# Tail of the MLP: last hidden operands, accumulator row loads, and the product order and final norm of the last row pair

A Trainium2 kernel in Tile, reviewed for correctness before it was run.

## The reference

~~~python
import jax, jax.numpy as jnp
from jax import lax
import numpy as np
D_MODEL = 1024
BATCH = 1
SEQ = 1024
DEPTH = 1
D_RG = D_MODEL
RG_BLOCK_W = 256
RG_BLOCKS = D_RG // RG_BLOCK_W
CONV_W = 4
RG_C = 8.0
HG_EXPAND = 128
HG_HEADS = D_MODEL // HG_EXPAND
HG_DK = HG_EXPAND
HG_DV = D_MODEL // HG_HEADS
HG_CHUNK = 32
F_MIN = 1e-30
D_FF = 4 * D_MODEL
NORM_EPS = 1e-6
SPLIT_SIZES = (D_RG, D_RG, HG_HEADS * HG_DK, HG_HEADS * HG_DK, HG_HEADS * HG_DV, HG_HEADS * HG_DV, D_MODEL, D_MODEL)
D_IN = sum(SPLIT_SIZES)
SPLIT_POINTS = tuple(np.cumsum(SPLIT_SIZES)[:-1].tolist())
kernel_name = 'hybrid_rglru_hgrn2_gated_trunk'
def rms_norm(x, gain):
    xf = x.astype(jnp.float32)
    y = xf * lax.rsqrt(jnp.mean(xf * xf, axis=-1, keepdims=True) + NORM_EPS)
    return (y * gain.astype(jnp.float32)).astype(x.dtype)
def causal_depthwise_conv(x, w, b):
    y = lax.conv_general_dilated(
        x, w[:, None, :].astype(x.dtype), window_strides=(1,),
        padding=((CONV_W - 1, 0),), dimension_numbers=('NWC', 'WIO', 'NWC'),
        feature_group_count=x.shape[-1])
    return y + b.astype(x.dtype)
def rg_lru(x, w_r, b_r, w_i, b_i, lam):
    B_, S_, _ = x.shape
    xf = x.astype(jnp.float32)
    xb = xf.reshape(B_, S_, RG_BLOCKS, RG_BLOCK_W)
    r = jax.nn.sigmoid(jnp.einsum('bsnj,njk->bsnk', xb, w_r.astype(jnp.float32)).reshape(B_, S_, D_RG) + b_r.astype(jnp.float32))
    i = jax.nn.sigmoid(jnp.einsum('bsnj,njk->bsnk', xb, w_i.astype(jnp.float32)).reshape(B_, S_, D_RG) + b_i.astype(jnp.float32))
    log_a = -RG_C * r * jax.nn.softplus(-lam.astype(jnp.float32))
    a = jnp.exp(log_a)
    u = jnp.sqrt(jnp.maximum(-jnp.expm1(2.0 * log_a), 0.0)) * (i * xf)
    def combine(left, right):
        a1, b1 = left
        a2, b2 = right
        return a1 * a2, a2 * b1 + b2
    _, h = lax.associative_scan(combine, (a, u), axis=1)
    return h.astype(x.dtype)
def hgrn2_chunkwise(q, k, log_f, v):
    B_, S_, H, DK = q.shape
    DV = v.shape[-1]
    n_chunks = S_ // HG_CHUNK
    def to_chunks(t):
        return t.reshape(B_, n_chunks, HG_CHUNK, H, t.shape[-1]).transpose(1, 0, 3, 2, 4)
    causal = jnp.tril(jnp.ones((HG_CHUNK, HG_CHUNK), dtype=bool))
    def step(state, chunk):
        qc, kc, lfc, vc = chunk
        cum = jnp.cumsum(lfc, axis=2)
        o_inter = jnp.einsum('bhtk,bhkv->bhtv', qc * jnp.exp(cum), state)
        rel = cum[:, :, :, None, :] - cum[:, :, None, :, :]
        decay = jnp.where(causal[:, :, None], jnp.exp(jnp.minimum(rel, 0.0)), 0.0)
        scores = jnp.einsum('bhtsk,bhsk->bhts', qc[:, :, :, None, :] * decay, kc)
        o_intra = jnp.einsum('bhts,bhsv->bhtv', scores, vc)
        last = cum[:, :, -1, :]
        k_to_end = kc * jnp.exp(jnp.minimum(last[:, :, None, :] - cum, 0.0))
        state = jnp.exp(last)[..., None] * state + jnp.einsum('bhsk,bhsv->bhkv', k_to_end, vc)
        return state, o_inter + o_intra
    state0 = jnp.zeros((B_, H, DK, DV), jnp.float32)
    _, o = lax.scan(step, state0, (to_chunks(q), to_chunks(k), to_chunks(log_f), to_chunks(v)))
    return o.transpose(1, 0, 3, 2, 4).reshape(B_, S_, H, DV)
def hybrid_mixer(h, lower_bound, w_in, conv_w, conv_b, w_r, b_r, w_i, b_i, lam, hg_norm, w_out):
    B_, S_, _ = h.shape
    proj = h @ w_in
    xa, ga, q, f, v, g, m_a, m_b = jnp.split(proj, SPLIT_POINTS, axis=-1)
    xa = causal_depthwise_conv(xa, conv_w, conv_b)
    y_a = rg_lru(xa, w_r, b_r, w_i, b_i, lam) * jax.nn.gelu(ga)
    qf = jax.nn.silu(q.astype(jnp.float32)).reshape(B_, S_, HG_HEADS, HG_DK)
    zf = f.astype(jnp.float32).reshape(B_, S_, HG_HEADS, HG_DK)
    lb = lower_bound.reshape(HG_HEADS, HG_DK)
    sig = jax.nn.sigmoid(zf)
    f_gate = lb + (1.0 - lb) * sig
    log_f = jnp.log(jnp.maximum(f_gate, F_MIN))
    kf = (1.0 - lb) * jax.nn.sigmoid(-zf)
    vf = v.astype(jnp.float32).reshape(B_, S_, HG_HEADS, HG_DV)
    o = rms_norm(hgrn2_chunkwise(qf, kf, log_f, vf), hg_norm)
    y_b = o.reshape(B_, S_, HG_HEADS * HG_DV).astype(h.dtype) * jax.nn.silu(g)
    y = jax.nn.sigmoid(m_a) * y_a + jax.nn.sigmoid(m_b) * y_b
    return y @ w_out
def setup_inputs(seed: int = 0) -> dict:
    key = jax.random.key(seed)
    ks = jax.random.split(key, 20)
    f32 = jnp.float32
    nrm = lambda k, shape, scale: jax.random.normal(k, shape, f32) * scale
    a_c = jax.random.uniform(ks[10], (DEPTH, D_RG), f32, minval=0.9, maxval=0.999)
    a0 = a_c ** (1.0 / RG_C)
    lam = jnp.log(a0) - jnp.log1p(-a0)
    return {
        'x': jax.random.normal(ks[0], (BATCH, SEQ, D_MODEL), f32),
        'lb_logits': nrm(ks[1], (DEPTH, HG_HEADS * HG_DK), 0.1),
        'norm_mix': 1.0 + nrm(ks[2], (DEPTH, D_MODEL), 0.02),
        'w_in': nrm(ks[3], (DEPTH, D_MODEL, D_IN), D_MODEL ** -0.5),
        'conv_w': nrm(ks[4], (DEPTH, CONV_W, D_RG), CONV_W ** -0.5),
        'conv_b': nrm(ks[5], (DEPTH, D_RG), 0.02),
        'w_r': nrm(ks[6], (DEPTH, RG_BLOCKS, RG_BLOCK_W, RG_BLOCK_W), RG_BLOCK_W ** -0.5),
        'b_r': nrm(ks[7], (DEPTH, D_RG), 0.02),
        'w_i': nrm(ks[8], (DEPTH, RG_BLOCKS, RG_BLOCK_W, RG_BLOCK_W), RG_BLOCK_W ** -0.5),
        'b_i': nrm(ks[9], (DEPTH, D_RG), 0.02),
        'lam': lam,
        'hg_norm': 1.0 + nrm(ks[11], (DEPTH, HG_DV), 0.02),
        'w_out': nrm(ks[12], (DEPTH, D_MODEL, D_MODEL), D_MODEL ** -0.5),
        'norm_mlp': 1.0 + nrm(ks[13], (DEPTH, D_MODEL), 0.02),
        'w_up': nrm(ks[14], (DEPTH, D_MODEL, D_FF), D_MODEL ** -0.5),
        'w_down': nrm(ks[15], (DEPTH, D_FF, D_MODEL), D_FF ** -0.5),
        'norm_final': 1.0 + nrm(ks[16], (D_MODEL,), 0.02),
    }
def reference(x, lb_logits, norm_mix, w_in, conv_w, conv_b, w_r, b_r, w_i, b_i, lam, hg_norm, w_out, norm_mlp, w_up, w_down, norm_final):
    sm = jax.nn.softmax(lb_logits.astype(jnp.float32), axis=0)
    lower_bounds = jnp.clip(jnp.cumsum(sm, axis=0) - sm[0], 0.0, 1.0)
    for l in range(DEPTH):
        h = rms_norm(x, norm_mix[l])
        x = x + hybrid_mixer(h, lower_bounds[l], w_in[l], conv_w[l], conv_b[l], w_r[l], b_r[l],
                             w_i[l], b_i[l], lam[l], hg_norm[l], w_out[l])
        h = rms_norm(x, norm_mlp[l])
        x = x + jnp.square(jax.nn.relu(h @ w_up[l])) @ w_down[l]
    return rms_norm(x, norm_final)
_drawn_inputs = setup_inputs
def setup_inputs(seed=0):
    import zlib
    import numpy as np
    out = dict(_drawn_inputs(seed))
    spreads = {}
    factors = {'norm_mix': 4.769,
     'b_r': 49.143,
     'b_i': 40.889,
     'hg_norm': 21.941,
     'norm_mlp': 13.672,
     'norm_final': 8.175,
     'conv_b': 4.785}
    for name, (base, spread) in spreads.items():
        noise = np.random.default_rng([zlib.crc32(name.encode()), seed]).standard_normal(out[name].shape)
        drawn = base * np.exp(spread * noise) if base else spread * noise
        out[name] = __import__('jax').numpy.asarray(drawn.astype(out[name].dtype))
    for name, factor in factors.items():
        out[name] = (out[name] * factor).astype(out[name].dtype)
    return out
~~~

## The kernel before

This version passed the check below.

Parts that the change does not touch are left out, as marked.

~~~python
from contextlib import ExitStack
import numpy as np
import concourse.bass as bass
import concourse.tile as tile
from concourse import mybir
from concourse._compat import with_exitstack
from concourse.masks import make_identity
F32 = mybir.dt.float32
F32R = mybir.dt.float32r
U8 = mybir.dt.uint8
AF = mybir.ActivationFunctionType
ALU = mybir.AluOpType
PSUM = bass.MemoryType.PSUM
DRAM = bass.MemoryType.DRAM
P = 128
D = 1024
S = 1024
T = 512
NC = S // T
NPAIR = 4
EPS = 1e-6
F_MIN = 1e-30
GELU_C = 0.7978845608028654
GROUPS = {"xa": 0, "ga": 1, "q": 2, "f": 3, "v": 4, "g": 5, "ma": 6, "mb": 7}
ORDER = ("xa", "q", "f0", "rg", "f1", "v")
GATES = ("g", "mb", "ga", "ma")
N_PAIR_TILES = 9
MIX_TILES = NPAIR * N_PAIR_TILES
OUT_TILES = 8
QUADS = 16
LEVELS = (2, 8)
GO = (26, 5, 3, 1, 1)
GO_FIRST = (16, 5, 2, 1, 2)
GO_SECOND_HALF = (26, 7, 3, 1, 1)
PV_LB, PV_CB, PV_BR, PV_BI, PV_LAM, PV_CW, PV_HG = 0, 8, 16, 24, 32, 40, 72
PV_N = 73
@with_exitstack
def trunk(ctx: ExitStack, tc: tile.TileContext, x, wts, mlp, pv, gains, mask_f, mask_u, out):
    nc = tc.nc
    V, A, G, PE = nc.vector, nc.scalar, nc.gpsimd, nc.tensor
    const = ctx.enter_context(tc.tile_pool(name="const", bufs=1))
    wp = ctx.enter_context(tc.tile_pool(name="wp", bufs=1))
    ps = ctx.enter_context(tc.tile_pool(name="ps", bufs=1, space=PSUM))
    dram = ctx.enter_context(tc.tile_pool(name="dram", bufs=1, space=DRAM))
    def opened(name, **how):
        cm = tc.tile_pool(name=name, bufs=1, reuse_waits="tile", **how)
# ... lines 47 to 49 left out
    def bank(tag, name):
        return ps.tile([P, 512], F32, tag=tag, name=name, bufs={"pj": 4, "sc": 2, "hg": 2}[tag])
# ... lines 52 to 57 left out
    seq = [wts[i] for i in pair_tiles]
    seq += [mlp[2 * QUADS + q, h] for q in range(2) for h in range(2)]
    n_mix = len(seq)
    seq += [wts[MIX_TILES + j] for j in range(OUT_TILES)]
    most = [n_mix]
    ready, made, rests, kept = {}, [0], {}, []
    in_order = [True]
    def keep(ins):
        if in_order[0]:
            tc.keep_in_program_order(ins)
    def split(src, h, lo, behind=None):
        ins = A.copy(h, src)
        keep(ins)
        if behind is not None:
            how = mybir.DependencyInfo(mybir.DependencyClass.NoSync, mybir.DependencyReason.DATA)
            tc.add_manual_dep(ins.ins, behind.ins.name, how, reason="split")
        ins = V.tensor_tensor(out=lo, in0=src, in1=h.bitcast(F32), op=ALU.subtract)
        keep(ins)
        return ins
    def raw_tile(name):
        return wp.tile([P, 1024], F32, tag="raw", name=name, bufs=4)
    def load_w(i):
        raw = raw_tile(f"raw{i}")
        nc.sync.dma_start(raw, seq[i])
        return raw
    def split_w(i, raw):
        if i < n_mix + 3:
            h, lo = (wp.tile([P, 1024], F32R, tag="w", name=f"w{q}{i}", bufs=6) for q in "HL")
        else:
            h, lo = (kept[0].tile([P, 1024], F32R, tag=f"k{q}{i - n_mix}", name=f"w{q}{i}") for q in "HL")
        at = pair_tiles[i] if i < len(pair_tiles) else None
        with tc.high_priority(400):
            if at in rests:
                A.copy(h, raw)
                nc.sync.dma_start(lo.bitcast(F32), rests[at])
                return h, lo
            split(raw, h, lo)
        if at is not None and at in pair_tiles[i + 1 :]:
            rests[at] = dram.tile([P, 1024], F32, tag=f"rest{at}", name=f"rest{at}")
            nc.sync.dma_start(rests[at], lo.bitcast(F32))
        return h, lo
    raws = []
    def fill_w(n):
        while made[0] < min(n, most[0]):
            i = made[0]
            raw = raws.pop(0) if raws else load_w(i)
            ready[made[0]] = split_w(i, raw)
            made[0] += 1
    def get_w(i, ahead=2):
        fill_w(i + ahead + 1)
        return ready.pop(i)
    used = [0]
    def next_w():
        used[0] += 1
        return get_w(used[0] - 1)
    pinned = [False]
    def pin(ins):
        if pinned[0]:
            tc.keep_in_program_order(ins)
    def mm3(o, ah, al, bh, bl, first, last, goes_on=False):
        how = {"skip_group_check": True} if goes_on else {}
        pin(PE.matmul(o, ah, bh, start=first, stop=False, **how))
        pin(PE.matmul(o, ah, bl, start=False, stop=False, **how))
        pin(PE.matmul(o, al, bh, start=False, stop=last, **how))
    ident = const.tile([P, P], F32, tag="ident", name="ident")
    make_identity(nc, ident)
    pvt = const.tile([P, PV_N], F32, tag="pvt", name="pvt")
    eps_t = const.tile([P, 1], F32, tag="eps", name="eps_t")
    G.memset(eps_t, EPS)
    mhalf = const.tile([P, 8], F32, tag="mhalf", name="mhalf")
    G.memset(mhalf, -0.5)
    def gain_tile(i, dma=nc.scalar.dma_start):
        g = const.tile([P, D], F32, tag="gain", name=f"gain{i}", bufs=1)
        dma(g, gains[i : i + 1, :].to_broadcast([P, D]))
        return g
    def norm_rows(xt, xn, gain, name, behind=None, square_behind=None):
        r = const.tile([P, 1], F32, tag="rstd", name=f"rstd_{name}", bufs=4)
        ins = A.activation(xn, xt, AF.Square, scale=D**-0.5, accum_out=r)
        keep(ins)
        if square_behind is not None:
            how = mybir.DependencyInfo(mybir.DependencyClass.NoSync, mybir.DependencyReason.DATA)
            tc.add_manual_dep(ins.ins, square_behind.ins.name, how, reason="rows")
        ins = V.tensor_scalar(r, r, EPS, None, op0=ALU.add)
        keep(ins)
        if behind is not None:
            how = mybir.DependencyInfo(mybir.DependencyClass.NoSync, mybir.DependencyReason.DATA)
            tc.add_manual_dep(ins.ins, behind.ins.name, how, reason="rows")
        keep(G.tensor_tensor(out=r, in0=r, in1=mhalf[:, 0:1], op=ALU.pow))
        keep(V.scalar_tensor_tensor(xn, xt, r[:, 0:1], gain, op0=ALU.mult, op1=ALU.mult))
    def transposed(xn, dst, tt, name):
        for h in range(2):
            pt = bank("hg", f"xT_{name}_{h}")
            for k in range(4):
                pin(PE.transpose(pt[:, k * P : (k + 1) * P], xn[:, (4 * h + k) * P : (4 * h + k + 1) * P], ident))
            cut = slice(tt * P, (tt + 1) * P)
            split(pt.rearrange("p (k t) -> p k t", k=4), dst[0][h][:, :, cut], dst[1][h][:, :, cut])
    hT = []
    for c in range(NC):
# ... lines 156 to 159 left out
    def a2_tile(pool, name):
        return pool.tile([P, 4, T], F32R, tag=name, name=name)
# ... lines 162 to 166 left out
    xt_cm = tc.tile_pool(name="xt", bufs=1, reuse_waits="tile")
    xt_pool = xt_cm.__enter__()
    def tile_x(name):
        return xt_pool.tile([P, D], F32, tag="xt", name=name, bufs=1)
    hd = [dram.tile([P, 4, T], F32, tag=f"hd{p}", name=f"hd{p}") for p in range(NPAIR)]
    od = [dram.tile([P, 4, T], F32, tag=f"od{p}", name=f"od{p}") for p in range(NPAIR)]
    yd = [dram.tile([P, 2, 4, T], F32, tag=f"yd{p}", name=f"yd{p}") for p in range(NPAIR)]
    g2d = dram.tile([P, 4, T], F32, tag="g2d", name="g2d")
    COMBOS = ("t1", "n2", "T3", "T4")
    cd = {o: dram.tile([P, 2, 4, T], F32, tag=f"cd{o}", name=f"cd{o}") for o in COMBOS}
    x2d = [dram.tile([P, D], F32, tag=f"x2_{t}", name=f"x2_{t}") for t in range(8)]
    gain0 = []
    mix = tc.tile_pool(name="mix", bufs=1, reuse_waits="tile")
    m = mix.__enter__()
    def mt(tag, name, shape=(P, T), dt=F32, bufs=1):
        return m.tile(list(shape), dt, tag=tag, name=name, bufs=bufs)
# ... lines 183 to 191 left out
    par = const.tile([P, 8, 8], F32, tag="par", name="par")
# ... lines 193 to 225 left out
    xcar = const.tile([P, 8, 3], F32, tag="xcar", name="xcar")
    G.memset(xcar, 0.0)
    hcar = const.tile([P, 8], F32, tag="hcar", name="hcar")
# ... lines 229 to 232 left out
    X_TAGS = ("v", "h", "on", "xc")
    behind_first = []
    gots = [{} for _ in range(NC * NPAIR)]
    def first_norm():
# ... lines 237 to 251 left out
        gain0.append(const.tile([P, D], F32, tag="gain", name="gain0", bufs=1))
# ... lines 253 to 261 left out
        def squares(tt):
            xn = xns[tt] = mt("f" if tt % 2 == 0 else "tmp", f"xn0{tt}", (P, D))
            r = rs[tt] = const.tile([P, 1], F32, tag="rstd", name=f"rstd_x0{tt}", bufs=4)
            if tt:
                keep(A.activation(xn, xts[tt], AF.Square, scale=D**-0.5, accum_out=r))
            else:
                two = const.tile([P, 2], F32, tag="ossq", name="first_sq", bufs=8)
# ... lines 269 to 271 left out
        def roots(tt):
            r = rs[tt]
            keep(V.tensor_scalar(r, r, EPS, None, op0=ALU.add))
            keep(G.tensor_tensor(out=r, in0=r, in1=mhalf[:, 0:1], op=ALU.pow))
        def scaled(tt):
            for h, cols in enumerate(halves) if tt == 0 else ((0, slice(0, D)),):
                g = gain0[0][:, cols] if tt else spread[h]
# ... lines 279 to 300 left out
        def w_high(i):
            ws[i] = tuple(wp.tile([P, 1024], F32R, tag="w", name=f"w{q}{i}", bufs=6) for q in "HL")
            keep(A.copy(ws[i][0], xraws[i]))
        def w_low(i):
# ... lines 305 to 307 left out
            rests[at] = dram.tile([P, 1024], F32, tag=f"rest{at}", name=f"rest{at}")
            nc.sync.dma_start(rests[at], lo.bitcast(F32))
        v = mt("v", "v_00", (P, 4, 256))
        def pv_pass(tt, hx, wx, h, last=False):
            if tt not in pv:
                pv[tt] = bank("pj" if tt < 3 else "sc", f"pv_00_{tt}"), [True]
# ... lines 314 to 383 left out
    def next_rows(tt, behind, square_behind=None):
        xt = tile_x(f"x{4 + tt}")
        nc.sync.dma_start(xt, x[(4 + tt) * P : (5 + tt) * P, :])
        xn = xt_pool.tile([P, D], F32, tag="xn", name=f"xn1{tt}", bufs=2)
        norm_rows(xt, xn, gain0[0], f"x1{tt}", behind, square_behind)
        return xn
    def make_combos(i):
# ... lines 391 to 404 left out
        for src, o in ((b11, "t1"), (b22, "n2"), (b12, "T3"), (b21, "T4")):
            if o in ("t1", "T3"):
                st = xt_pool.tile([P, 2, 2, 256], F32, tag="xn", name=f"st{o}{i}", bufs=2)
# ... lines 408 to 482 left out
    def conv(c, p, xc, xps, behind=None):
        for s in range(2):
# ... lines 485 to 487 left out
            for j in range(3):
# ... lines 489 to 496 left out
                if behind is not None:
                    how = mybir.DependencyInfo(mybir.DependencyClass.NoSync, mybir.DependencyReason.DATA)
                    tc.add_manual_dep(ins.ins, behind.ins.name, how, reason="behind")
# ... lines 500 to 505 left out
    def rg_lru(c, p, got, xc, xh, xl):
# ... lines 507 to 511 left out
        def on_act(*a, **k):
            ins = A.activation(*a, **k)
            if last:
                how = mybir.DependencyInfo(mybir.DependencyClass.NoSync, mybir.DependencyReason.DATA)
                tc.add_manual_dep(ins.ins, last[-1].ins.name, how, reason="on_act")
# ... lines 517 to 559 left out
    def f_of(c, p, pp):
# ... lines 561 to 569 left out
        return ff, kk
    def hgrn(c, p, got, go):
        q1, f, kk = got["q1"], got["f"], got["kk"]
        nm, first = f"{c}{p}", c + p == 0
# ... lines 574 to 615 left out
        def take(n):
            nonlocal off
            off += n
            return seg[:, off - n : off]
        def sums(t4, g):
            after = take(3 * g).rearrange("p (a b) -> p a b", b=3)
            before = take(2 * g).rearrange("p (a b) -> p a b", b=2)
# ... lines 623 to 933 left out
    PLAN = (
# ... lines 935 to 937 left out
    BANK = {"X": "pj", "Y": "sc", "Z": "hg"}
    def combos(b11, b21, b22, b12):
        V.tensor_tensor(out=b11, in0=b11, in1=b12, op=ALU.subtract)
        V.tensor_tensor(out=b12, in0=b22, in1=b12, op=ALU.subtract)
        V.scalar_tensor_tensor(b22, b11, -1.0, b22, op0=ALU.mult, op1=ALU.subtract)
        V.scalar_tensor_tensor(b21, b22, -1.0, b21, op0=ALU.mult, op1=ALU.subtract)
    ops_w, raw_q = {}, {}
    def load_quad(i, raws=raw_tile, dma=nc.sync.dma_start):
        raw_q[i] = [raws(f"q{i}{h}") for h in range(2)]
        for h in range(2):
            dma(raw_q[i][h], mlp[i, h])
    def quad_steps(i, pools, raws=raw_tile, minus=False):
        ops = ops_w[i] = {}
        s = []
        def sums(behind=None):
# ... lines 953 to 957 left out
            if behind is not None:
                how = mybir.DependencyInfo(mybir.DependencyClass.NoSync, mybir.DependencyReason.DATA)
                tc.add_manual_dep(ins.ins, behind.ins.name, how, reason="sums")
            if minus:
                V.scalar_tensor_tensor(sa[:, 1, :], sa[:, 0, :], -1.0, a11, op0=ALU.mult, op1=ALU.subtract)
            else:
                V.tensor_tensor(out=sa[:, 1, :], in0=sa[:, 0, :], in1=a11, op=ALU.add)
            V.tensor_tensor(out=sb[:, 0, :], in0=a21, in1=a11, op=ALU.add)
            V.tensor_tensor(out=sb[:, 1, :], in0=a12 if minus else sa[:, 1, :], in1=sa[:, 1, :] if minus else a12, op=ALU.subtract if minus else ALU.add)
        def single(behind=None):
            t = pools[0].tile([P, 2, 512], F32R, tag="w1", name=f"wA11{i}", bufs=2)
            split(raw_q[i][0][:, 0:512], t[:, 0, :], t[:, 1, :], behind)
            ops["A11"] = (t[:, 0, :], t[:, 1, :])
        def pair(src, names):
            def go(pool=None, tag=None, bufs=None):
                if pool:
                    t = pool.tile([P, 2, 1024], F32R, tag=tag, name=f"w{names[0]}{i}", bufs=bufs)
                    h, lo = t[:, 0], t[:, 1]
                else:
                    h, lo = (pools[1].tile([P, 1024], F32R, tag="w", name=f"w{names[0]}{i}{q}", bufs=6) for q in "HL")
                split(src(), h, lo)
                for j, o in enumerate(names):
                    cols = slice(j * 512, (j + 1) * 512)
                    ops[o] = (h[:, cols], lo[:, cols])
            return go
        return {
            "sums": sums,
            "a": single,
            "b": pair(lambda: s[0], ("s1", "s2")),
            "c": pair(lambda: s[1], ("s3", "s4")),
            "d": pair(lambda: raw_q[i][1], ("A12", "A22")),
        }
    w1p, close_w1 = opened("w1")
# ... lines 991 to 993 left out
    pad.tile([P, 56], F32, tag="pad", name="pad")
    np_, close_np = opened("np", side="right")
    gop = {"B11": (hT[0], 0), "B21": (hT[0], 1), "B22": (hT[1], 1)}
    gop = {o: tuple(s_[q][h] for q in range(2)) for o, (s_, h) in gop.items()}
    for o in ("t1", "n2", "T4", "T3"):
        pool = np_ if o in ("t1", "n2") else tp
        gop[o] = tuple(pool.tile([P, 4, T], F32R, tag=o + q, name=f"g{o}{q}") for q in "HL")
    own = list(range(2, QUADS))
    loads = []
    def in_turn(out, src):
        with tc.high_priority(600):
            ins = nc.sync.dma_start(out, src)
        if loads:
            how = mybir.DependencyInfo(mybir.DependencyClass.NoSync, mybir.DependencyReason.DATA)
            tc.add_manual_dep(ins.ins, loads[-1].ins.name, how, reason="in_turn")
        loads.append(ins)
    GQ = 2 * QUADS
    gwork, gb, gbank, ge, live, added = {}, {}, {}, {}, {}, {}
    def behind_steps(ins):
        how = mybir.DependencyInfo(mybir.DependencyClass.NoSync, mybir.DependencyReason.DATA)
        tc.add_manual_dep(ins.ins, added[own[1], 4].ins.name, how, reason="behind_steps")
    SIGN = (1.0, -1.0, -1.0, 1.0)
    def gp_tile(tag, name):
        return gp.tile([P, 4, T], F32, tag=tag, name=name, bufs=4 if tag == "b" else 1)
    def gate_step(q, step):
# ... lines 1019 to 1030 left out
        if step < 3:
            ge[q, step] = gp.tile([P, T], F32, tag="e", name=f"ge{step}_{q}", bufs=4)
# ... lines 1033 to 1038 left out
    def sigmoids(o, b):
        for j in (0, 2, 3, 1):
            A.activation(o[:, j, :], b[:, j, :], AF.Sigmoid, scale=SIGN[j])
    def load_4(src, name):
        t = gp_tile("ld", name)
        nc.sync.dma_start(t, src)
        return t
    def gate_work(q):
# ... lines 1047 to 1057 left out
        elif gate == 2:
            t = gp_tile("sg", f"sg{q}")
            A.activation(t, b, AF.Square)
            ins = V.tensor_scalar(t, t, 0.044715, 1.0, op0=ALU.mult, op1=ALU.add)
            if q == own[0]:
                behind_steps(ins)
            V.tensor_tensor(out=t, in0=t, in1=b, op=ALU.mult)
            for two in (slice(0, 2), slice(2, 4)):
                ins = A.activation(t[:, two, :], t[:, two, :], AF.Tanh, scale=GELU_C)
                if q == own[0]:
                    how = mybir.DependencyInfo(mybir.DependencyClass.NoSync, mybir.DependencyReason.DATA)
                    tc.add_manual_dep(ins.ins, added[own[2], 0].ins.name, how, reason="tanh")
            for cut, one in ((slice(0, 4, 3), 1.0), (slice(1, 3), -1.0)):
                V.scalar_tensor_tensor(b[:, cut, :], t[:, cut, :], one, b[:, cut, :], op0=ALU.add, op1=ALU.mult)
            h = load_4(hd[p], f"h{p}")
            V.scalar_tensor_tensor(b, b, 0.5, h, op0=ALU.mult, op1=ALU.mult)
            live["g1"] = b
        else:
            g1, g2 = live.pop("g1"), live.pop("g2")
            last = p + 1 == NPAIR
            yh, yl = gp_tile("sg", f"yH{p}").bitcast(F32R), gp_tile("ld", f"yL{p}").bitcast(F32R)
            for c in range(NC):
                two = slice(2 * c, 2 * c + 2)
                for j in (2 * c, 2 * c + 1):
                    A.activation(b[:, j, :], b[:, j, :], AF.Sigmoid, scale=SIGN[j])
                ins = V.tensor_tensor(out=b[:, two, :], in0=b[:, two, :], in1=g1[:, two, :], op=ALU.mult)
                if q == own[1]:
                    how = mybir.DependencyInfo(mybir.DependencyClass.NoSync, mybir.DependencyReason.DATA)
                    tc.add_manual_dep(ins.ins, added[own[2], 4].ins.name, how, reason="sums of the next")
                for j in (2 * c, 2 * c + 1):
                    op = ALU.add if p == 0 or SIGN[j] > 0 else ALU.subtract
                    ins = V.tensor_tensor(out=b[:, j, :], in0=b[:, j, :], in1=g2[:, j, :], op=op)
                    if q == own[1]:
                        how = mybir.DependencyInfo(mybir.DependencyClass.NoSync, mybir.DependencyReason.DATA)
                        tc.add_manual_dep(ins.ins, added[own[2], 4].ins.name, how, reason="sums of the next")
                if last and c == 0:
                    split(b[:, two, :], yt[0][p][:, 0], yt[0][p][:, 1])
                else:
                    split(b[:, two, :], yh[:, two, :], yl[:, two, :])
                    for t, y in enumerate((yh, yl)):
                        nc.sync.dma_start(yd[p][:, t, two, :], y[:, two, :].bitcast(F32))
    def with_o(p):
        o = load_4(od[p], f"o{p}")
# ... lines 1101 to 1104 left out
    def y_tiles(pool, c):
        yt[c] = [pool.tile([P, 2, 2, T], F32R, tag=f"y{p}", name=f"y{c}{p}") for p in range(NPAIR)]
        for p in range(NPAIR - (c == 0)):
            nc.sync.dma_start(yt[c][p].bitcast(F32), yd[p][:, :, 2 * c : 2 * c + 2, :])
    def ykt(c, ku):
        p, s = divmod(ku, 2)
        t = yt[c][p]
        return t[:, 0, s, :], t[:, 1, s, :]
    def ykt1(part, ku):
        p, s = divmod(ku, 2)
        t = yt[1, part][p]
        return t[:, 0, 1 - s, :], t[:, 1, 1 - s, :]
    def load_combo(o):
        for q in range(2):
            in_turn(gop[o][q].bitcast(F32), cd[o][:, q])
    def load_late(out, src):
        in_turn(out, src) if out is not raw_q[GQ + own[1]][1] else None
    for q in own[:2]:
        load_quad(GQ + q, dma=in_turn if q == own[0] else load_late)
# ... lines 1124 to 1187 left out
    for part, pool in enumerate((n2p, y1p)):
        yt[1, part] = [pool.tile([P, 2, 2, 2 * P], F32R, tag=f"y{part}{p}", name=f"y1{part}{p}") for p in range(NPAIR)]
# ... lines 1190 to 1196 left out
    x2a = [rowp.tile([P, D], F32, tag=f"x2a{t}", name=f"x2a{t}") for t in range(4)]
# ... lines 1198 to 1203 left out
    def homes(*names):
        h2p.append(opened(f"h2{len(h2p)}", side="right"))
        for o in names:
            hop[o] = [h2p[-1][0].tile([P, 4, T], F32R, tag=o + q, name=f"h2{o}{q}") for q in ("H", "L")]
# ... lines 1208 to 1210 left out
    def second_norm(tt, half):
# ... lines 1212 to 1215 left out
        xn = n2p.tile([P, D], F32, tag=home, name=f"xn_h{t}", bufs=3 if home == "xn" else 1)
        norm_rows(xs, xn, gain1, f"h{t}")
        b = braw[tt, half] = xn.rearrange("p (h t) -> p h t", h=2)
        def op_split(src, o):
            return split(src.rearrange("p (k t) -> p k t", k=4), hop[o][0][:, :, cut], hop[o][1][:, :, cut])
        def turned():
# ... lines 1222 to 1228 left out
        def operands():
# ... lines 1230 to 1234 left out
            for ins in (op_split(b22, "B22"), V.tensor_tensor(out=b12, in0=b22, in1=b12, op=ALU.subtract)):
                how = mybir.DependencyInfo(mybir.DependencyClass.NoSync, mybir.DependencyReason.DATA)
                if tt > 1:
                    tc.add_manual_dep(ins.ins, t1_ops[-1].ins.name, how, reason="t1")
# ... lines 1239 to 1242 left out
            if tt > 1:
                tc.add_manual_dep(last.ins, n2_ops[-1].ins.name, how, reason="n2")
            yield
            last = V.scalar_tensor_tensor(b21, b22, -1.0, b21, op0=ALU.mult, op1=ALU.subtract)
            if tt > 1:
                tc.add_manual_dep(last.ins, n2_ops[-1].ins.name, how, reason="n2")
# ... lines 1249 to 1256 left out
    work, b_of, bank_of, e_of, copied = {}, {}, {}, {}, {}
    def product(q, step):
        bk, wo, ho = PLAN[step]
        first = (q, bk) not in bank_of
# ... lines 1261 to 1283 left out
    for part in range(2):
        tts = (2 * part, 2 * part + 1)
        for tt in tts:
            x2s[tt] = n2p.tile([P, D], F32, tag="x2", name=f"x2s{tt}", bufs=2)
# ... lines 1288 to 1309 left out
        for i, tt in enumerate(tts):
            if part:
                product(i, 0)
            nc.sync.dma_start(x2d[4 + tt], x2s[tt])
            turn, ops = second_norm(tt, 1)
            rest.append(ops)
            if part:
                turn()
            else:
                turns[1, 0, i + 1] = turn
    with tc.high_priority(400):
        work[0]["d"]()
    product(0, 3)
    with tc.high_priority(400):
        work[0]["c"]()
    for k in ("sums", "b", "c", "d"):
        work[1][k]()
    load_quad(2)
    work[2] = quad_steps(2, (w1p, wp))
    work[2]["a"]()
    product(2, 0)
    close_kp()
    homes("n2", "T3", "T4")
    rest_of_it()
    close_y()
    close_n2()
    ust, close_ust = opened("ust")
    up, close_up = opened("up")
    ep, close_ep = opened("ep")
    U_GROUPS = (("B11", "B21"), ("B22",), ("t1", "T4"), ("n2", "T3"))
    u_d = {
        (q, g): dram.tile([P, 2 * len(g) * T], F32, tag=f"u{q}{g[0]}", name=f"u{q}{g[0]}")
        for q in range(QUADS - 2)
        for g in U_GROUPS
    }
    u_ops, last_u = {}, [None]
    def u_tile(pool, q, g, many):
        t = pool.tile([P, 2, len(g), T], F32R, tag=f"u{len(g)}", name=f"u{q}{g[0]}", bufs=many[len(g) - 1])
        u_ops[q].update({o: (t[:, 0, j, :], t[:, 1, j, :]) for j, o in enumerate(g)})
        return t
    def hidden(q, step):
        o = bank_of[q, PLAN[step][0]] if (q, step) in ((0, 0), (1, 0), (2, 0), (0, 3)) else product(q, step)
        if q not in b_of:
            b_of[q] = up.tile([P, 4, T], F32, tag="b", name=f"b{q}", bufs=2)
        b = b_of[q]
        if step < 3:
            e_of[q, step] = ep.tile([P, T], F32, tag="e", name=f"e{step}_{q}", bufs=4)
            copied[q, step] = A.copy(e_of[q, step], o)
        elif step < 6:
            at, e = {3: (0, 0), 4: (2, 1), 5: (3, 2)}[step]
            V.tensor_tensor(out=b[:, at, :], in0=o, in1=e_of.pop((q, e)), op=ALU.add)
            A.activation(b[:, at, :], b[:, at, :], AF.Relu, scale=-1.0 if at == 2 else 1.0)
            A.activation(b[:, at, :], b[:, at, :], AF.Square)
        else:
            A.activation(b[:, 1, :], o, AF.Relu, scale=-1.0)
            A.activation(b[:, 1, :], b[:, 1, :], AF.Square)
    def hidden_ops(q, pool, many, keep_it):
        b = b_of.pop(q)
        u_ops[q] = {}
        def made(g, src, behind=None):
            t = u_tile(pool, q, g, many)
            last_u[0] = split(src, t[:, 0], t[:, 1], behind)
            if not keep_it:
                nc.sync.dma_start(u_d[q, g], t.rearrange("p a b c -> p (a b c)").bitcast(F32))
        made(U_GROUPS[0], b[:, 0:2, :])
        made(U_GROUPS[1], b[:, 2:3, :])
        combos(*(b[:, i, :] for i in range(4)))
        def others(behind=None):
            made(U_GROUPS[2], b[:, 0:2, :], behind)
            made(U_GROUPS[3], b[:, 2:4, :], behind)
        return others
    for q, step in ((0, 0), (1, 0), (0, 3), (0, 1), (0, 2), (0, 5), (0, 4), (0, 6)):
        with tc.high_priority(300):
            hidden(q, step)
    pinned[0] = False
    others = hidden_ops(0, ust, (1, 3), False)
    for q in range(1, QUADS):
        n = q + 1 if q + 1 < QUADS else QUADS + QUADS - 2
        if n > 2:
            work[n] = quad_steps(n, (w1p, wp))
        for step in range(q == 1, 7):
            hidden(q, step)
            if step == 2 and q < QUADS - 1:
                others(copied[q, 2])
            if step == 1 and n > 2:
                load_quad(n)
            for k in {2: ("sums", "a", "b"), 5: ("c",), 6: ("d",)}.get(step, ()):
                if k == "a" and 2 < n < QUADS:
                    work[n][k](copied[q, 2])
                elif (n, k) != (2, "a"):
                    work[n][k]()
        if q < QUADS - 1:
            others = hidden_ops(q, ust, (1, 3), q == QUADS - 2)
            if q == QUADS - 2:
                others()
    for _, close in reversed(h2p):
        close()
    late_w1, close_late_w1 = opened("late_w1", side="right")
    late_w, close_late_w = opened("late_w", side="right")
    late_raw, close_late_raw = opened("late_raw", side="right")
    acc0, close_acc0 = opened("acc0", side="right")
    late_u, close_late_u = opened("late_u", side="right")
    hidden_ops(QUADS - 1, late_u, (2, 5), True)()
    close_ep()
    close_up()
    acc1, close_acc1 = opened("acc1", side="right")
    x2 = [(acc0, acc1)[t // 4].tile([P, D], F32, tag="acc", name=f"acc{t}", bufs=4) for t in range(8)]
    def raw_late(name):
        return late_raw.tile([P, 1024], F32, tag="raw", name=name, bufs=4)
    def load_u(q, pool, many):
        u_ops[q] = {}
        for g in U_GROUPS:
            t = u_tile(pool, q, g, many)
            nc.sync.dma_start(t.rearrange("p a b c -> p (a b c)").bitcast(F32), u_d[q, g])
    n_kb = QUADS // 2
    order = [QUADS - 2, QUADS - 1] + list(range(QUADS - 2))
    side = [((w1p, wp), ust, (1, 3)), ((late_w1, late_w), late_u, (2, 5))]
    raw_of = (raw_tile, raw_late)
    late_loads = []
    def noted(out, src):
        late_loads.append(nc.sync.dma_start(out, src))
    def behind_late(out, src):
        how = mybir.DependencyInfo(mybir.DependencyClass.NoSync, mybir.DependencyReason.DATA)
        tc.add_manual_dep(nc.sync.dma_start(out, src).ins, late_loads[-1].ins.name, how, reason="behind_late")
    with tc.high_priority(160):
        load_quad(QUADS + order[1], raw_late, noted)
        w_late = work[QUADS + order[1]] = quad_steps(QUADS + order[1], side[1][0], raw_late)
        for k in ("sums", "a", "b", "c", "d"):
            w_late[k]()
    for t in (0, 4, 1, 5, 2, 6, 3, 7):
        nc.scalar.dma_start(x2[t], x2d[t])
    gain2 = gain_tile(2)
    ADDS = (
        ("X", 0, 0, ALU.add), ("Y", 1, 1, ALU.subtract), ("X", 0, 1, ALU.add), ("Z", 0, 0, ALU.add),
        ("X", 1, 1, ALU.subtract), ("Y", 0, 1, ALU.add), ("X", 1, 0, ALU.subtract),
    )
    ssqs, with_gain = {}, {}
    def finish(t, hf, whole):
        cols = slice(hf * 512, (hf + 1) * 512)
        if t not in ssqs:
            ssqs[t] = const.tile([P, 2], F32, tag="ossq", name=f"ossq{t}", bufs=8)
            with_gain[t] = (raw_tile(f"gx{t}"), cols)
            V.tensor_tensor(out=with_gain[t][0][:, 512:], in0=x2[t][:, cols], in1=gain2[:, cols], op=ALU.mult)
        ssq = ssqs[t]
        gx, cols_g = with_gain[t]
        A.activation(gx[:, 0:512], x2[t][:, cols], AF.Square, accum_out=ssq[:, hf : hf + 1])
        if whole:
            V.tensor_tensor(out=ssq[:, 0:1], in0=ssq[:, 0:1], in1=ssq[:, 1:2], op=ALU.add)
            A.activation(ssq[:, 0:1], ssq[:, 0:1], AF.Sqrt, bias=eps_t, scale=1.0 / D)
            V.reciprocal(ssq[:, 0:1], ssq[:, 0:1])
            V.scalar_tensor_tensor(
                x2[t][:, cols], x2[t][:, cols], ssq[:, 0:1], gain2[:, cols], op0=ALU.mult, op1=ALU.mult
            )
            A.activation(gx[:, 512:], gx[:, 512:], AF.Identity, scale=ssq[:, 0:1])
            nc.scalar.dma_start(out[t * P : (t + 1) * P, cols_g], gx[:, 512:])
            nc.sync.dma_start(out[t * P : (t + 1) * P, cols], x2[t][:, cols])
    for kb in range(n_kb):
        last = kb + 1 == n_kb
        qs = order[2 * kb : 2 * kb + 2]
        for half in range(2):
            pairs = (2 * half, 2 * half + 1)
            banks = {}
            if half == 1 and not last:
                nq = [QUADS + v for v in order[2 * kb + 2 : 2 * kb + 4]]
                for i in range(2):
                    load_quad(nq[i], raw_of[i], behind_late)
                    work[nq[i]] = quad_steps(nq[i], side[i][0], raw_of[i])
            alone = last and half == 1
            for step, (bk, wo, uo), prs in [
                (i, plan, prs) for prs in ([(pr,) for pr in pairs] if alone else [pairs]) for i, plan in enumerate(PLAN)
            ]:
                first = (bk, prs[0]) not in banks
                for i, q in enumerate(qs):
                    wh, wl = ops_w[QUADS + q][wo]
                    uh, ul = u_ops[q][uo]
                    for pr in prs:
                        if first and i == 0:
                            banks[bk, pr] = bank(BANK[bk], f"d{bk}{kb}{pr}")
                        cut = slice(pr * P, (pr + 1) * P)
                        mm3(banks[bk, pr], uh[:, cut], ul[:, cut], wh, wl, first and i == 0, i == 1, not first)
                for pr in prs:
                    _, ci, cj, op = ADDS[step]
                    dst = x2[pr + 4 * cj][:, ci * 512 : (ci + 1) * 512]
                    V.tensor_tensor(out=dst, in0=dst, in1=banks[bk, pr], op=op)
                    if last and step >= 3:
                        finish(pr + 4 * cj, ci, step >= 5)
                if half == 1 and not last:
                    for i, k in {0: ((0, "sums"), (0, "a")), 2: ((0, "b"),), 3: ((1, "sums"), (1, "a")), 4: ((1, "b"),), 5: ((0, "c"),), 6: ((0, "d"), (1, "c"), (1, "d"))}.get(step, ()):
                        work[nq[i]][k](*((last_u[0],) if k == "sums" and kb == 0 else ()))
            if half == 1 and not last:
                for i in range(2):
                    load_u(order[2 * kb + 2 + i], *side[i][1:])
    for close in (close_acc1, close_late_u, close_acc0, close_late_raw, close_late_w, close_late_w1, close_pad, close_ust, close_w1):
        close()
def _pairs(w):
    n = w.shape[1] // 256
    t = w.reshape(2, 4, P, n, 256).transpose(3, 0, 2, 1, 4)
    return t.reshape(n, 2, P, 1024)
def _weights(w_in, w_r, w_i, w_out):
    tiles = []
    win = _pairs(w_in)
    for p in range(NPAIR):
        for name in ORDER:
            if name == "rg":
                r = np.concatenate([w_r[p].reshape(2, P, 256), w_i[p].reshape(2, P, 256)])
                tiles.append(r.transpose(1, 0, 2).reshape(1, P, 1024))
            elif name[:1] == "f":
                tiles.append(win[GROUPS["f"] * 4 + p][int(name[1:])][None])
            else:
                tiles.append(win[GROUPS[name] * 4 + p])
    wo = w_out.reshape(4, 2, P, 2, 512).transpose(3, 0, 2, 1, 4)
    tiles.append(wo.reshape(8, P, 1024))
    return np.ascontiguousarray(np.concatenate(tiles))
def _mlp_quads(w_up, w_down, w_in):
    order = [(0, 0), (1, 0), (0, 1), (1, 1)]
    up = w_up.reshape(2, 4, P, QUADS, 2, P).transpose(3, 4, 0, 2, 1, 5)
    up = np.stack([up[:, i, j].reshape(QUADS, P, 512) for i, j in order], axis=1)
    down = w_down.reshape(QUADS, 2, P, 2, 512).transpose(0, 3, 1, 2, 4)
    down = np.stack([down[:, i, j] for i, j in order], axis=1)
    gates = np.stack([w_in[:, GROUPS[n] * D : (GROUPS[n] + 1) * D] for n in GATES])
    gates = gates.reshape(4, 2, 4, P, NPAIR, 2, P).transpose(4, 0, 5, 1, 3, 2, 6)
    gates = np.stack([gates[:, :, i, j].reshape(QUADS, P, 512) for i, j in order], axis=1)
    both = np.concatenate([up, down, gates]).reshape(3 * QUADS, 2, 2, P, 512).transpose(0, 1, 3, 2, 4)
    return np.ascontiguousarray(both.reshape(3 * QUADS, 2, P, 1024))
def _masks():
    s = (np.arange(P) % 32)[:, None]
# ... lines 1536 to 1545 left out
):
# ... lines 1547 to 1563 left out
    args = [nc.dram_tensor(n, a.shape, mybir.dt.from_np(a.dtype), kind="ExternalInput").ap() for n, a in arrays.items()]
    o = nc.dram_tensor("y_out", (S, D), F32, kind="ExternalOutput").ap()
# ... lines 1566 to 1570 left out
~~~

## The change

The change shortens the end of the kernel. The operands of the last hidden quad are made piece by piece, with `t1` in its own tile, so that casts and sums interleave and the first down products start sooner. Scheduling edges place the weight casts of the first two down quads around them, and the first accumulator rows go through the sync queue ahead of later operand loads. For the last row pair the seven products run in a new chained order, with the final product cut in two column halves, so that part of normalising rows 7 and 3, and the first store of row 7, overlaps the remaining matmuls.

~~~diff
--- before.py
+++ after.py
@@ -64,16 +64,22 @@
     in_order = [True]
     def keep(ins):
         if in_order[0]:
             tc.keep_in_program_order(ins)
-    def split(src, h, lo, behind=None):
-        ins = A.copy(h, src)
+    casts = {}
+    def held(ins, behind, reason="order"):
+        how = mybir.DependencyInfo(mybir.DependencyClass.NoSync, mybir.DependencyReason.DATA)
+        tc.add_manual_dep(ins.ins, behind.ins.name, how, reason=reason)
+        return ins
+    def split(src, h, lo, behind=None, lo_behind=None, name=None):
+        ins = casts[name] = A.copy(h, src)
         keep(ins)
         if behind is not None:
-            how = mybir.DependencyInfo(mybir.DependencyClass.NoSync, mybir.DependencyReason.DATA)
-            tc.add_manual_dep(ins.ins, behind.ins.name, how, reason="split")
+            held(ins, behind)
         ins = V.tensor_tensor(out=lo, in0=src, in1=h.bitcast(F32), op=ALU.subtract)
         keep(ins)
+        if lo_behind is not None:
+            held(ins, lo_behind)
         return ins
     def raw_tile(name):
         return wp.tile([P, 1024], F32, tag="raw", name=name, bufs=4)
     def load_w(i):
@@ -113,13 +119,18 @@
     pinned = [False]
     def pin(ins):
         if pinned[0]:
             tc.keep_in_program_order(ins)
-    def mm3(o, ah, al, bh, bl, first, last, goes_on=False):
+    def mm3(o, ah, al, bh, bl, first, last, goes_on=False, chain=None):
         how = {"skip_group_check": True} if goes_on else {}
-        pin(PE.matmul(o, ah, bh, start=first, stop=False, **how))
-        pin(PE.matmul(o, ah, bl, start=False, stop=False, **how))
-        pin(PE.matmul(o, al, bh, start=False, stop=last, **how))
+        for a, b, begins, ends in ((ah, bh, first, False), (ah, bl, False, False), (al, bh, False, last)):
+            ins = PE.matmul(o, a, b, start=begins, stop=ends, **how)
+            pin(ins)
+            if chain is not None:
+                edge = mybir.DependencyInfo(mybir.DependencyClass.NoSync, mybir.DependencyReason.DATA)
+                if chain:
+                    tc.add_manual_dep(ins.ins, chain[-1].ins.name, edge, reason="last products")
+                chain.append(ins)
     ident = const.tile([P, P], F32, tag="ident", name="ident")
     make_identity(nc, ident)
     pvt = const.tile([P, PV_N], F32, tag="pvt", name="pvt")
     eps_t = const.tile([P, 1], F32, tag="eps", name="eps_t")
@@ -968,15 +979,15 @@
             t = pools[0].tile([P, 2, 512], F32R, tag="w1", name=f"wA11{i}", bufs=2)
             split(raw_q[i][0][:, 0:512], t[:, 0, :], t[:, 1, :], behind)
             ops["A11"] = (t[:, 0, :], t[:, 1, :])
         def pair(src, names):
-            def go(pool=None, tag=None, bufs=None):
+            def go(pool=None, tag=None, bufs=None, lo_behind=None):
                 if pool:
                     t = pool.tile([P, 2, 1024], F32R, tag=tag, name=f"w{names[0]}{i}", bufs=bufs)
                     h, lo = t[:, 0], t[:, 1]
                 else:
                     h, lo = (pools[1].tile([P, 1024], F32R, tag="w", name=f"w{names[0]}{i}{q}", bufs=6) for q in "HL")
-                split(src(), h, lo)
+                split(src(), h, lo, None, lo_behind, (names[0], i))
                 for j, o in enumerate(names):
                     cols = slice(j * 512, (j + 1) * 512)
                     ops[o] = (h[:, cols], lo[:, cols])
             return go
@@ -1081,10 +1092,9 @@
                 for j in (2 * c, 2 * c + 1):
                     A.activation(b[:, j, :], b[:, j, :], AF.Sigmoid, scale=SIGN[j])
                 ins = V.tensor_tensor(out=b[:, two, :], in0=b[:, two, :], in1=g1[:, two, :], op=ALU.mult)
                 if q == own[1]:
-                    how = mybir.DependencyInfo(mybir.DependencyClass.NoSync, mybir.DependencyReason.DATA)
-                    tc.add_manual_dep(ins.ins, added[own[2], 4].ins.name, how, reason="sums of the next")
+                    held(ins, added[own[2], 4])
                 for j in (2 * c, 2 * c + 1):
                     op = ALU.add if p == 0 or SIGN[j] > 0 else ALU.subtract
                     ins = V.tensor_tensor(out=b[:, j, :], in0=b[:, j, :], in1=g2[:, j, :], op=op)
                     if q == own[1]:
@@ -1341,9 +1351,9 @@
         (q, g): dram.tile([P, 2 * len(g) * T], F32, tag=f"u{q}{g[0]}", name=f"u{q}{g[0]}")
         for q in range(QUADS - 2)
         for g in U_GROUPS
     }
-    u_ops, last_u = {}, [None]
+    u_ops, last_u, summed, last_combo = {}, [None], {}, [None]
     def u_tile(pool, q, g, many):
         t = pool.tile([P, 2, len(g), T], F32R, tag=f"u{len(g)}", name=f"u{q}{g[0]}", bufs=many[len(g) - 1])
         u_ops[q].update({o: (t[:, 0, j, :], t[:, 1, j, :]) for j, o in enumerate(g)})
         return t
@@ -1356,9 +1366,9 @@
             e_of[q, step] = ep.tile([P, T], F32, tag="e", name=f"e{step}_{q}", bufs=4)
             copied[q, step] = A.copy(e_of[q, step], o)
         elif step < 6:
             at, e = {3: (0, 0), 4: (2, 1), 5: (3, 2)}[step]
-            V.tensor_tensor(out=b[:, at, :], in0=o, in1=e_of.pop((q, e)), op=ALU.add)
+            summed[q, step] = V.tensor_tensor(out=b[:, at, :], in0=o, in1=e_of.pop((q, e)), op=ALU.add)
             A.activation(b[:, at, :], b[:, at, :], AF.Relu, scale=-1.0 if at == 2 else 1.0)
             A.activation(b[:, at, :], b[:, at, :], AF.Square)
         else:
             A.activation(b[:, 1, :], o, AF.Relu, scale=-1.0)
@@ -1392,9 +1402,10 @@
             if step == 2 and q < QUADS - 1:
                 others(copied[q, 2])
             if step == 1 and n > 2:
                 load_quad(n)
-            for k in {2: ("sums", "a", "b"), 5: ("c",), 6: ("d",)}.get(step, ()):
+            c, d = "cd" if q < QUADS - 1 else "dc"
+            for k in {2: ("sums", "a", "b"), 5: (c,), 6: (d,)}.get(step, ()):
                 if k == "a" and 2 < n < QUADS:
                     work[n][k](copied[q, 2])
                 elif (n, k) != (2, "a"):
                     work[n][k]()
@@ -1408,20 +1419,40 @@
     late_w, close_late_w = opened("late_w", side="right")
     late_raw, close_late_raw = opened("late_raw", side="right")
     acc0, close_acc0 = opened("acc0", side="right")
     late_u, close_late_u = opened("late_u", side="right")
-    hidden_ops(QUADS - 1, late_u, (2, 5), True)()
+    def last_hidden_ops(q, pool, many):
+        b = b_of.pop(q)
+        b11, b21, b22, b12 = (b[:, i, :] for i in range(4))
+        u_ops[q] = {}
+        B22 = u_tile(pool, q, U_GROUPS[1], many)
+        B = u_tile(pool, q, U_GROUPS[0], many)
+        tT, nT = (u_tile(pool, q, g, many) for g in U_GROUPS[2:4])
+        t1 = ep.tile([P, T], F32, tag="e", name=f"t1_{q}", bufs=4)
+        with tc.high_priority(100):
+            split(b11, B[:, 0, 0, :], B[:, 1, 0, :])
+            V.tensor_tensor(out=t1, in0=b11, in1=b12, op=ALU.subtract)
+            last_combo[0] = V.tensor_tensor(out=b12, in0=b22, in1=b12, op=ALU.subtract)
+            split(t1, tT[:, 0, 0, :], tT[:, 1, 0, :], name=("t1", q))
+            split(b22, B22[:, 0, 0, :], B22[:, 1, 0, :])
+            V.scalar_tensor_tensor(b22, t1, -1.0, b22, op0=ALU.mult, op1=ALU.subtract)
+            split(b21, B[:, 0, 1, :], B[:, 1, 1, :])
+            split(b[:, 2:4, :], nT[:, 0], nT[:, 1], name=("n2", q))
+            V.scalar_tensor_tensor(b21, b22, -1.0, b21, op0=ALU.mult, op1=ALU.subtract)
+            last_u[0] = split(b21, tT[:, 0, 1, :], tT[:, 1, 1, :])
+    last_hidden_ops(QUADS - 1, late_u, (2, 5))
     close_ep()
     close_up()
     acc1, close_acc1 = opened("acc1", side="right")
-    x2 = [(acc0, acc1)[t // 4].tile([P, D], F32, tag="acc", name=f"acc{t}", bufs=4) for t in range(8)]
+    x2 = {t: acc0.tile([P, D], F32, tag="acc", name=f"acc{t}", bufs=4) for t in range(4)}
+    x2.update({t: acc1.tile([P, D], F32, tag=f"acc{t}", name=f"acc{t}") for t in (7, 6, 4, 5)})
     def raw_late(name):
         return late_raw.tile([P, 1024], F32, tag="raw", name=name, bufs=4)
     def load_u(q, pool, many):
         u_ops[q] = {}
         for g in U_GROUPS:
             t = u_tile(pool, q, g, many)
-            nc.sync.dma_start(t.rearrange("p a b c -> p (a b c)").bitcast(F32), u_d[q, g])
+            held(nc.sync.dma_start(t.rearrange("p a b c -> p (a b c)").bitcast(F32), u_d[q, g]), rows_first[-1])
     n_kb = QUADS // 2
     order = [QUADS - 2, QUADS - 1] + list(range(QUADS - 2))
     side = [((w1p, wp), ust, (1, 3)), ((late_w1, late_w), late_u, (2, 5))]
     raw_of = (raw_tile, raw_late)
@@ -1434,17 +1465,85 @@
     with tc.high_priority(160):
         load_quad(QUADS + order[1], raw_late, noted)
         w_late = work[QUADS + order[1]] = quad_steps(QUADS + order[1], side[1][0], raw_late)
         for k in ("sums", "a", "b", "c", "d"):
-            w_late[k]()
+            w_late[k](**({"lo_behind": summed[QUADS - 1, 4]} if k in "cd" else {}))
+    held(casts["A12", QUADS + order[0]], casts["t1", QUADS - 1])
+    held(casts["n2", QUADS - 1], casts["A12", QUADS + order[0]])
+    held(casts["A12", QUADS + order[1]], casts["n2", QUADS - 1])
+    held(casts["s3", QUADS + order[0]], casts["n2", QUADS - 1])
+    rows_first = []
     for t in (0, 4, 1, 5, 2, 6, 3, 7):
-        nc.scalar.dma_start(x2[t], x2d[t])
+        if t % 4 < 2:
+            rows_first.append(nc.sync.dma_start(x2[t], x2d[t]))
+        else:
+            nc.scalar.dma_start(x2[t], x2d[t])
     gain2 = gain_tile(2)
     ADDS = (
         ("X", 0, 0, ALU.add), ("Y", 1, 1, ALU.subtract), ("X", 0, 1, ALU.add), ("Z", 0, 0, ALU.add),
         ("X", 1, 1, ALU.subtract), ("Y", 0, 1, ALU.add), ("X", 1, 0, ALU.subtract),
     )
     ssqs, with_gain = {}, {}
+    MEAN = D**-0.5
+    def last_rows(product, add):
+        def fourth(k):
+            return slice(256 * k, 256 * k + 256)
+        def scaled(t, k, r):
+            return V.scalar_tensor_tensor(
+                x2[t][:, fourth(k)], x2[t][:, fourth(k)], r, gain2[:, fourth(k)], op0=ALU.mult, op1=ALU.mult
+            )
+        def stored(t, k, src, dma=nc.sync.dma_start):
+            dma(out[t * P : (t + 1) * P, fourth(k)], src)
+        junk = [raw_tile(f"gx{t}") for t in (7, 3)]
+        s7 = const.tile([P, 2], F32, tag="ossq", name="ossq7", bufs=8)
+        s3 = const.tile([P, 2], F32, tag="ossq", name="ossq3", bufs=8)
+        p0 = const.tile([P, 1], F32, tag="rstd", name="part0", bufs=4)
+        for step in (2, 1, 4):
+            product(step, 3)
+            add(step, 3)
+        G.tensor_tensor(out=junk[0][:, 512:768], in0=x2[7][:, fourth(3)], in1=gain2[:, fourth(3)], op=ALU.mult)
+        A.activation(junk[0][:, 0:512], x2[7][:, 512:], AF.Square, scale=MEAN, accum_out=s7[:, 1:2])
+        V.tensor_scalar(s7[:, 1:2], s7[:, 1:2], EPS, None, op0=ALU.add)
+        product(5, 3)
+        add(5, 3)
+        A.activation(junk[0][:, 0:512], x2[7][:, 0:512], AF.Square, scale=MEAN, accum_out=s7[:, 0:1])
+        A.activation(s7[:, 0:1], s7[:, 0:1], AF.Sqrt, bias=s7[:, 1:2], scale=1.0)
+        r7 = s7[:, 0:1]
+        product(6, 3)
+        sum6 = add(6, 3)
+        for k in (2, 3):
+            g = slice(256 * k, 256 * k + 256)
+            G.tensor_tensor(out=junk[1][:, g], in0=x2[3][:, fourth(k)], in1=gain2[:, fourth(k)], op=ALU.mult)
+        A.activation(junk[1][:, 0:512], x2[3][:, 512:], AF.Square, scale=MEAN, accum_out=s3[:, 1:2])
+        held(V.reciprocal(r7, r7), sum6)
+        sums = []
+        for part in range(2):
+            o = product(3, 3, part)
+            dst = x2[3][:, fourth(part)]
+            sums.append(V.tensor_tensor(out=dst, in0=dst, in1=o, op=ALU.add))
+            A.activation(
+                junk[1][:, fourth(part)], dst, AF.Square, scale=MEAN, accum_out=(p0 if part == 0 else s3)[:, 0:1]
+            )
+            if part == 0:
+                held(scaled(7, 0, r7), sums[0])
+                stored(7, 0, x2[7][:, fourth(0)])
+        V.tensor_scalar(s3[:, 1:2], s3[:, 1:2], EPS, None, op0=ALU.add)
+        bias = V.tensor_tensor(out=s3[:, 1:2], in0=s3[:, 1:2], in1=p0, op=ALU.add)
+        held(bias, sums[1])
+        root = A.activation(s3[:, 0:1], s3[:, 0:1], AF.Sqrt, bias=s3[:, 1:2], scale=1.0)
+        for k in (1, 2):
+            held(scaled(7, k, r7), bias)
+            stored(7, k, x2[7][:, fourth(k)])
+        held(A.activation(junk[0][:, 768:], junk[0][:, 512:768], AF.Identity, scale=r7), root)
+        stored(7, 3, junk[0][:, 768:])
+        r3 = s3[:, 0:1]
+        V.reciprocal(r3, r3)
+        for i, dma in enumerate((nc.sync.dma_start, nc.scalar.dma_start)):
+            g = slice(512 + 256 * i, 768 + 256 * i)
+            scaled(3, i, r3)
+            A.activation(junk[1][:, g], junk[1][:, g], AF.Identity, scale=r3)
+            stored(3, i, x2[3][:, fourth(i)])
+            stored(3, 2 + i, junk[1][:, g], dma)
     def finish(t, hf, whole):
         cols = slice(hf * 512, (hf + 1) * 512)
         if t not in ssqs:
             ssqs[t] = const.tile([P, 2], F32, tag="ossq", name=f"ossq{t}", bufs=8)
@@ -1474,11 +1573,35 @@
                 for i in range(2):
                     load_quad(nq[i], raw_of[i], behind_late)
                     work[nq[i]] = quad_steps(nq[i], side[i][0], raw_of[i])
             alone = last and half == 1
+            chain = []
+            def product(step, pr, part=None):
+                bk, wo, uo = PLAN[step]
+                first = (bk, pr) not in banks or part is not None
+                cut = slice(pr * P, (pr + 1) * P)
+                these = slice(0, 512) if part is None else slice(256 * part, 256 * part + 256)
+                for i, q in enumerate(qs):
+                    wh, wl = ops_w[QUADS + q][wo]
+                    uh, ul = u_ops[q][uo]
+                    if first and i == 0:
+                        banks[bk, pr] = bank(BANK[bk], f"d{bk}{kb}{pr}" if part is None else f"d{bk}{kb}{pr}_{part}")
+                    o = banks[bk, pr][:, 0 : these.stop - these.start]
+                    mm3(
+                        o, uh[:, cut], ul[:, cut], wh[:, these], wl[:, these], first and i == 0, i == 1, not first,
+                        chain,
+                    )
+                return o
+            def add(step, pr):
+                bk, ci, cj, op = ADDS[step]
+                dst = x2[pr + 4 * cj][:, ci * 512 : (ci + 1) * 512]
+                return V.tensor_tensor(out=dst, in0=dst, in1=banks[bk, pr], op=op)
             for step, (bk, wo, uo), prs in [
-                (i, plan, prs) for prs in ([(pr,) for pr in pairs] if alone else [pairs]) for i, plan in enumerate(PLAN)
+                (i, plan, prs) for prs in ([pairs[0:1]] if alone else [pairs]) for i, plan in enumerate(PLAN)
             ]:
+                if alone and step == 6:
+                    product(0, 3)
+                    add(0, 3)
                 first = (bk, prs[0]) not in banks
                 for i, q in enumerate(qs):
                     wh, wl = ops_w[QUADS + q][wo]
                     uh, ul = u_ops[q][uo]
@@ -1488,15 +1611,18 @@
                         cut = slice(pr * P, (pr + 1) * P)
                         mm3(banks[bk, pr], uh[:, cut], ul[:, cut], wh, wl, first and i == 0, i == 1, not first)
                 for pr in prs:
                     _, ci, cj, op = ADDS[step]
-                    dst = x2[pr + 4 * cj][:, ci * 512 : (ci + 1) * 512]
-                    V.tensor_tensor(out=dst, in0=dst, in1=banks[bk, pr], op=op)
+                    ins = add(step, pr)
+                    if (kb, half, step) == (0, 0, 0):
+                        held(ins, last_combo[0])
                     if last and step >= 3:
                         finish(pr + 4 * cj, ci, step >= 5)
                 if half == 1 and not last:
                     for i, k in {0: ((0, "sums"), (0, "a")), 2: ((0, "b"),), 3: ((1, "sums"), (1, "a")), 4: ((1, "b"),), 5: ((0, "c"),), 6: ((0, "d"), (1, "c"), (1, "d"))}.get(step, ()):
                         work[nq[i]][k](*((last_u[0],) if k == "sums" and kb == 0 else ()))
+            if alone:
+                last_rows(product, add)
             if half == 1 and not last:
                 for i in range(2):
                     load_u(order[2 * kb + 2 + i], *side[i][1:])
     for close in (close_acc1, close_late_u, close_acc0, close_late_raw, close_late_w, close_late_w1, close_pad, close_ust, close_w1):
~~~

## The check

The check is the build for the chip, then a run in the instruction-level simulator with its race detector on. The run must end, and the outputs must be finite and agree with the reference within bounds. The ways it can end:

A. it passes
B. a data race: two accesses to the same memory (SBUF, PSUM or DRAM) that nothing orders, a PSUM bank conflict among them
C. a semaphore race: a wait that different increments can meet, or an increment or clear that is not ordered with a wait and can change what the wait sees
D. deadlock or hang: instructions wait on each other for ever, whether the build finds the cycle, the simulator stops, or the run times out
E. NaN or inf turns up in an output or on the way
F. wrong values: finite, but they differ from the reference by more than the check allows
G. a read of memory that was never written or still holds another tile's data, or an access out of bounds
H. the build refuses the kernel: no space, an operand or instruction that the hardware rules do not allow, or a check of the builder such as low-precision accumulation
I. the chip stops the program with an error

## The review, before the run

**Edges against trace order (least trusted).** `held(casts["A12", QUADS + order[0]], casts["t1", QUADS - 1])` makes a cast traced at q=15, step 5 wait for one traced later. `casts["s3", QUADS + order[0]]` likewise waits for the later `n2` cast.
- The keys exist: n = 30 when q = 15, `order[0]` = 14, and `pair` stores `(names[0], i)`.
- The ACT order is t1(15), A12(30), n2(15), then A12(31) and s3(30).
- t1(15) needs only the step 3 and step 5 results of quad 15 and a `late_u` slot. The quad 15 products use quad 15 weights, so nothing leads back to A12(30).
- The six `w` slots are first written b30, d30, c30. The swap `"dc"` agrees with the edges, since s3 comes after A12.
- If `in_order[0]` were still true, `keep` would close a cycle. The line that clears it is not shown. The `high_priority` calls around later `split` calls would be pointless if it were still set.

**`last_hidden_ops`.**
- The algebra matches `combos`: t1 = b11−b12, b12 = b22−b12, b22 = −t1−b22, b21 = −b22−b21.
- B22 and B21 are split before their sources are overwritten, and B11 stays intact because t1 has its own tile.
- `nT` takes `b[:, 2:4, :]` as n2, T3. `tT` column 0 is t1 and column 1 is T4, matching `U_GROUPS`.
- `t1` is the fourth `e` tile against `bufs=4`. Quad 15 fills three of five `u2` and one of two `u1` slots.

**Row loads.**
- `acc1` has four one-slot tags instead of one four-slot tag, so it is the same size.
- `x2` is now a dict and is only indexed.
- `rows_first` is filled before the first `load_u` call. Both DMAs of that edge issue from sync.

**Rebinding `product`.** The second definition replaces the one `hidden` closes over, but every `hidden` call has already run. `banks`, `qs`, `kb` and `chain` are read at call time.

**Product order for pr=3.** The order is 0, 2, 1, 4, 5, 6, 3.
- X still accumulates 0, 2, 4, 6 with an `add` after each. Y accumulates 1, 5. Z holds only 3.
- `chain` follows trace order, so it is acyclic. Step 6 of pr=2 is outside it and uses another X bank.
- Each half of step 3 takes a fresh `hg` bank, writes columns 0:256 with its own start and stop, and only those columns are read. With two `hg` slots, the second half waits for the pr=2 Z tile, which `add(3, 2)` frees.

**`last_rows`.**
- x2[7] columns 512: are final after 1 and 4, and 0:512 after 2 and 5. x2[3] columns 512: are final after 6, and 0:512 after both halves of 3. Every square is traced after its final add.
- Row 7 is sqrt(first half + (second half + EPS)). Row 3 adds `p0` into the bias. `scale=MEAN` squared gives 1/D.
- All eight 256-column stores hit distinct slices, and each value gets gain and reciprocal once. `fourth(3)` of row 7 and quarters 2 and 3 of row 3 go through `junk`.
- In `raw`, gx2, gx6, gx7 and gx3 fill four slots after the half-0 tiles are released. `ossq` still serves eight final rows, and `finish` no longer touches 3 or 7.
- Sqrt reads `s7[:, 0:1]` just after ACT writes it through `accum_out`. That is a same-engine read after write. The Trainium skill's VectorE page warns that such a read is stale without a wait, but Tile tracks the operand, as it does for the Relu then Square pair.

**Other edges.** Each joins instructions of one issuing engine: DVE to DVE, ACT to ACT, sync to sync or PE to PE. Data waits remain Tile's.

**Layouts and dtypes.** The 256-column F32R slices, GpSimd SBUF-only multiplies and [P,1] scalars are legal. No GpSimd operand is in PSUM.

A 80%, B 4%, C 1%, D 7%, E 1%, F 2%, G 1%, H 3%, I 1%

Forecast: A

## The result

The version passed the check. It also gave the right result on a Trainium2 chip.

## Why

The run ended with outputs within bounds. No run with a part left out is shown, so the places below are explained from the code.

**Edges that point forward in the trace.** `held(casts["A12", QUADS + order[0]], casts["t1", QUADS - 1])` holds an instruction traced in the q = 15 trip behind one traced after that loop. The full ACT order asked for is t1(15), A12(30), n2(15), then A12(31) and s3(30). The t1 cast needs `b11` and `b12`, which come from steps 3 and 5 of quad 15, and a slot in `late_u`. Quad 15's up products use quad 15's own weights, so no visible path leads from t1 back to A12(30).

The line that makes this agree with the slots is `c, d = "cd" if q < QUADS - 1 else "dc"`. Tiles of tag `w` are first written in code order. In the last trip, A12(30) now comes at step 5 and s3(30) at step 6, the same order as the edges.

With the old "cd" order, s3(30) would stand earlier in code and A12(30) later. A12(30) would need its `w` slot after s3(30)'s first write. The s3(30) cast would wait for n2(15), which waits for A12(30). That is a cycle over slots, which the build would report. Not run.

**Operands of the last quad.** Every sum but `t1` overwrites one of its sources, so order decides the values. `split(b22, ...)` stands before `V.scalar_tensor_tensor(b22, t1, -1.0, b22, ...)`, and `split(b21, ...)` stands before `b21` is rewritten. `b12 = b22 - b12` is also taken while `b22` is still the original. Rewriting `b22` before either reader would have given finite wrong numbers. Not run. `t1` has its own `e` tile, the fourth against `bufs=4` after quad 15's three.

**Row pair 3 in a new order.** The steps run 0, 2, 1, 4, 5, 6, 3. Bank X is a running sum read after each of 0, 2, 4 and 6, and Y after 1 and 5. Both sequences keep their old order, and `chain` fixes the order on PE. Swapping 4 and 6 would have subtracted the wrong partial sum from two half rows. Not run. The Trainium skill's PSUM page says that hardware allows a synchronised read in the middle of an accumulation group. Each `add` reads the bank as a tracked operand before the next product writes it.

**The split product 3.** `first = (bk, pr) not in banks or part is not None` gives each half a fresh `hg` tile with its own start. Only columns 0:256 are written and read. With two slots, the pair's Z tiles run Z2, Z3 part 0, Z3 part 1. `add(3, 2)`, traced before both halves, is the last reader of Z2, so the last tile need not wait for the read of part 0.

**The final norm.** x2[7] columns 512: are final after steps 1 and 4, and columns 0:512 after 2 and 5. x2[3] columns 512: are final after 6, and columns 0:512 after 0 and both halves of 3. Each square is traced after its last add, so the operand dependency orders it. `scale=MEAN` makes each sum a share of the row's mean square. EPS and the earlier partial sums enter through the Sqrt bias and the last partial sum is the Sqrt's input, each exactly once. Each of the eight 256-column pieces is multiplied by gain and reciprocal once and stored once.

**What stays open.** No printed line clears `in_order[0]`, and the entries of PLAN are left out. The pass agrees with the reading of both but does not show them. Whether the new order saves time is not shown.

## On a chip

The version also gave the right result on the chip, so correctness on that run is settled. The Trainium skill's ScalarE activation page gives Sqrt, which both rows' norms rest on, a loose generation budget and advises measuring it. That rests on the skill page; the speed of the new tail rests on nothing shown.

## The review in hindsight

The forecast was right. The deciding step was to write out the ACT order of the forward edges, "t1(15), A12(30), n2(15), then A12(31) and s3(30)", and to compare it with the first writes of the `w` slots, "b30, d30, c30". That comparison is what answers the suspicion of a cycle over the `w` slots, because the swap to "dc" makes the two orders agree.

The check of product order was also concrete. It listed which steps each bank accumulates and named the columns that are final before each square.

One step rested on inference: that `in_order[0]` is cleared was argued from `high_priority` calls that would otherwise be pointless. No line that clears it is printed above, so it could not be read directly, and the review said that it is not shown.

## What to carry to other kernels

When a scheduling edge makes an earlier-traced instruction wait for a later one, write down the whole order it asks for on that engine and compare it with the code order of first writes in every tag involved. If two tiles of one tag are asked for in the opposite order, swap the code as well. When products that accumulate into one bank are reordered, list the sequence per bank and confirm that each intermediate read still sees the same partial sum. When a norm is split in parts, name for each column range the last add that makes it final.
